# A change to a kernel

A Trainium2 kernel in Tile. Each change is traced through the code before it is run; then its result is given, and at the end why.

## The inputs

From the reference program:

~~~python
D_MODEL = 2048
BATCH = 1
SEQ = 256
DEPTH = 1
MIX_WIDTH = D_MODEL
SSM_WIDTH = MIX_WIDTH // 2
SSM_GROUP = 16
SSM_GROUPS = SSM_WIDTH // SSM_GROUP
SSM_STATE = 64
SGU_WIDTH = MIX_WIDTH - SSM_WIDTH
SGU_HEADS = 8
SGU_HEAD_DIM = SGU_WIDTH // SGU_HEADS
SGU_CHUNK = 128
IN_WIDTH = SSM_WIDTH + 2 * SGU_WIDTH
D_FF = 4 * D_MODEL
EPS = 1e-6
DT_MIN = 1e-3
DT_MAX = 1e-1
kernel_name = "hymba_style_s5_sgu_hybrid_layer"
_first_inputs = setup_inputs
_narrow_inputs = setup_inputs
~~~

The reference program's inputs, by name, type and shape:

~~~text
x: float32 [1, 256, 2048]
norm_mix_g: float32 [1, 2048]
w_in: float32 [1, 2048, 3072]
ssm_a_re: float32 [1, 64, 64]
ssm_a_im: float32 [1, 64, 64]
ssm_b_re: float32 [1, 64, 64, 16]
ssm_b_im: float32 [1, 64, 64, 16]
ssm_c_re: float32 [1, 64, 16, 64]
ssm_c_im: float32 [1, 64, 16, 64]
ssm_d: float32 [1, 64, 16]
ssm_log_dt: float32 [1, 64]
ssm_glu_w: float32 [1, 1024, 1024]
ssm_glu_b: float32 [1, 1024]
sgu_ln_g: float32 [1, 1024]
sgu_ln_b: float32 [1, 1024]
sgu_w: float32 [1, 8, 128, 128]
sgu_b: float32 [1, 8, 128]
out_norm_ssm_g: float32 [1, 1024]
out_norm_sgu_g: float32 [1, 1024]
w_out: float32 [1, 2048, 2048]
norm_mlp_g: float32 [1, 2048]
w_up: float32 [1, 2048, 8192]
w_down: float32 [1, 8192, 2048]
norm_final_g: float32 [2048]
~~~

## The kernel

This version passes the check below.

~~~python
import math
from contextlib import ExitStack
import concourse.bass as bass
import concourse.tile as tile
from concourse import mybir
from concourse.masks import make_identity
from concourse._compat import with_exitstack
F32 = mybir.dt.float32
F32R = mybir.dt.float32r
I32 = mybir.dt.int32
BF16 = mybir.dt.bfloat16
AF = mybir.ActivationFunctionType
ALU = mybir.AluOpType
AX = mybir.AxisListType
PSUM = bass.MemoryType.PSUM
P = 128
D = 2048
S = 256
DFF = 8192
W1024 = 1024
NPAIR = 32
ROUNDS = 4
RP = NPAIR // ROUNDS
T4 = 4
NC4 = S // T4
EPS = 1e-6
MAGIC = 12582912.0
TWO_PI = 2.0 * math.pi
Z_PACE, PACE = 1.8, 4
WARMUPS = 8
def _split3(v):
    import struct
    def top(x, bits):
        m, e = math.frexp(x)
        return math.ldexp(math.floor(m * (1 << bits)) / (1 << bits), e)
    def f32(x):
        return struct.unpack("f", struct.pack("f", x))[0]
    a = top(v, 11)
    b = top(v - a, 11)
    return a, b, f32(v - a - b)
@with_exitstack
def hybrid_layer_kernel(
    ctx: ExitStack,
    tc: tile.TileContext,
    x, norm_mix_g, w_in, a_re, a_im, b_re, b_im, c_re, c_im, ssm_d, log_dt, glu_w, glu_b,
    ln_g, ln_b, sgu_w, sgu_b, ong_ssm, ong_sgu, w_out, norm_mlp_g, w_up, w_down, norm_final_g,
    out,
):
    nc = tc.nc
    V, A, T, G = nc.vector, nc.scalar, nc.tensor, nc.gpsimd
    x = x[0]
    w_in, glu_w, sgu_w, sgu_b = w_in[0], glu_w[0], sgu_w[0], sgu_b[0]
    w_out, w_up, w_down = w_out[0], w_up[0], w_down[0]
    out = out[0]
    const = ctx.enter_context(tc.tile_pool(name="const", bufs=1))
    apool = ctx.enter_context(tc.tile_pool(name="apool", bufs=1))
    blkp = ctx.enter_context(tc.tile_pool(name="blkp", bufs=4))
    dpool = ctx.enter_context(tc.tile_pool(name="dpool", bufs=1, space=bass.MemoryType.DRAM))
    psa = ctx.enter_context(tc.tile_pool(name="psa", bufs=4, space=PSUM))
    psx = ctx.enter_context(tc.tile_pool(name="psx", bufs=1, space=PSUM))
    pss_ = ctx.enter_context(tc.tile_pool(name="pss", bufs=3, space=PSUM))
    wp1 = ctx.enter_context(tc.tile_pool(name="wp1", bufs=3))
    tmpool = ctx.enter_context(tc.tile_pool(name="tmpool", bufs=2))
    front = ExitStack()
    sp = front.enter_context(tc.tile_pool(name="ssmp", bufs=1))
    uid = [0]
    def nm(s):
        uid[0] += 1
        return f"{s}_{uid[0]}"
    def blk(shape, dt=F32, name="blk"):
        return blkp.tile(shape, dt, tag="blk", name=nm(name))
    def acc(shape, name="acc"):
        return psa.tile(shape, F32, tag="acc", name=nm(name))
    def aux(shape, name="aux"):
        return psx.tile(shape, F32, tag="aux", name=nm(name))
    def sx(shape, name="sx"):
        return pss_.tile(shape, F32, tag="sx", name=nm(name))
    def sq2k(shape, tag, bufs, name=None):
        return sp.tile(shape, F32, tag=tag, bufs=bufs, name=nm(name or tag))
    def tmpm(shape, dt=F32, name="tmpm"):
        return tmpool.tile(shape, dt, tag="tmpm", name=nm(name))
    def tmp(shape, name="tmp"):
        return sq2k(shape, "tmp", 4, name)
    def split(hi, lo, src):
        A.activation(hi, src, AF.Copy)
        V.tensor_sub(lo, src, hi.bitcast(F32))
    bg = []
    debt = [-8.0]
    def pump(d):
        debt[0] += d
        while bg and debt[0] > 0:
            try:
                with tc.high_priority(offset=0):
                    c = next(bg[0])
                debt[0] -= c[0] + 0.4 * c[1] + 1 * c[2]
            except StopIteration:
                bg.pop(0)
    def drain_bg():
        while bg:
            pump(1e9)
    KS = 2
    stream = {"pool": wp1, "fine": True, "kd": 2, "raw": 4, "d": 0.0}
    hooks = []
    def wparts(w, k0, nk, c0, places=None):
        wp, kd = stream["pool"], stream["kd"]
        for q in range(0, nk, kd):
            raw = wp.tile([P, kd, 512], F32, tag="raw", bufs=stream["raw"], name=nm("raw"))
            r0_ = (k0 + q) * P
            fine = stream.pop("fine", False)
            step = 1 if fine else kd
            for s in range(0, kd, step):
                nc.sync.dma_start(
                    raw[:, s : s + step],
                    w[r0_ + s * P : r0_ + (s + step) * P, c0 : c0 + 512].rearrange("(k p) c -> p k c", p=P),
                )
                if fine and s == 0:
                    hooks.pop(0)()
            if hooks:
                hooks.pop(0)()
            for s in range(0, kd, KS):
                if places:
                    hi, lo = places[(q + s) // KS]
                else:
                    hi = wp.tile([P, KS, 512], F32R, tag="whi", bufs=3, name=nm("whi"))
                    lo = wp.tile([P, KS, 512], F32R, tag="wlo", bufs=3, name=nm("wlo"))
                if fine:
                    for kk in range(KS):
                        split(hi[:, kk], lo[:, kk], raw[:, s + kk])
                else:
                    split(hi, lo, raw[:, s : s + KS])
                yield q + s, hi, lo
    def block_A(w, k0, nk, c0, act):
        banks = [acc([P, 2, S], "accA") for _ in range(2)]
        for kp0, hi, lo in wparts(w, k0, nk, c0):
            for m in range(4):
                o = banks[m // 2][:, m % 2]
                ms = slice(m * P, m * P + P)
                for kk in range(KS):
                    kp = kp0 + kk
                    xh, xl = act(kp)
                    first = kp == 0 and m % 2 == 0
                    T.matmul(o, hi[:, kk, ms], xh, start=first, stop=False, skip_group_check=True)
                    T.matmul(o, hi[:, kk, ms], xl, start=False, stop=False, skip_group_check=True)
                    T.matmul(o, lo[:, kk, ms], xh, start=False, stop=(kp == nk - 1), skip_group_check=True)
                pump(stream["d"] / 4)
        return banks
    def block_B(w, k0, nk, c0, act):
        banks = [acc([P, 512], "accB") for _ in range(2)]
        for kp0, hi, lo in wparts(w, k0, nk, c0):
            for t in range(2):
                ts_ = slice(t * P, t * P + P)
                for kk in range(KS):
                    kp = kp0 + kk
                    xh, xl = act(kp)
                    T.matmul(banks[t], xh[:, ts_], hi[:, kk], start=(kp == 0), stop=False)
                    T.matmul(banks[t], xh[:, ts_], lo[:, kk], start=False, stop=False)
                    T.matmul(banks[t], xl[:, ts_], hi[:, kk], start=False, stop=(kp == nk - 1))
                    pump(stream["d"] / 4)
        return banks
    xin = [blk([P, D], name="xin") for _ in range(2)]
    gnat = const.tile([16, P], F32, name="gnat")
    vnat = blk([40, P], name="vnat")
    anat = tmp([64, P], "anat")
    ldt_all = tmp([P, 64], "ldt_all")
    dnat = tmp([32, 4, 32], "dnat")
    def load_x(c, n=512):
        cs_ = slice(c, c + n)
        for t in range(2):
            nc.sync.dma_start(xin[t][:, cs_], x[t * P : (t + 1) * P, cs_])
    def load_small():
        nc.sync.dma_start(anat[0:32, :], a_re[0].rearrange("(q g) p -> q (g p)", g=2))
        nc.sync.dma_start(anat[32:64, :], a_im[0].rearrange("(q g) p -> q (g p)", g=2))
        nc.sync.dma_start(ldt_all, log_dt[0].partition_broadcast(P))
    def load_vecs():
        r0 = 0
        for v in (norm_mlp_g, ong_ssm, ong_sgu, glu_b):
            n = v.shape[1] // P
            nc.sync.dma_start(vnat[r0 : r0 + n, :], v[0].rearrange("(k p) -> k p", p=P))
            r0 += n
    nc.sync.dma_start(gnat, norm_mix_g[0].rearrange("(k p) -> k p", p=P))
    load_x(0, 256)
    ident = const.tile([P, P], F32, name="ident")
    make_identity(nc, ident)
    onesm = const.tile([P, P], F32, name="onesm")
    V.memset(onesm, 1.0)
    ones = onesm[:, 0:1]
    halfpi = const.tile([P, 1], F32, name="halfpi")
    V.memset(halfpi, math.pi / 2)
    eps_c = const.tile([P, 1], F32, name="eps_c")
    V.memset(eps_c, EPS)
    warm = const.tile([P, 1], F32, name="warm")
    A.activation(warm, eps_c, AF.Sin)
    vecs = const.tile([P, 56], F32, name="vecs")
    g_mix, g_mlp = vecs[:, 0:16], vecs[:, 16:32]
    g_ssm, g_sgu, gb = vecs[:, 32:40], vecs[:, 40:48], vecs[:, 48:56]
    def rstd_newton(dst, ss, scale, n):
        m = const.tile([P, n], F32, name=nm("rn_m"))
        t1 = const.tile([P, n], F32, name=nm("rn_t"))
        V.tensor_scalar(m, ss, scale, EPS, ALU.mult, ALU.add)
        V.tensor_scalar(dst.bitcast(I32), m.bitcast(I32), 1, None, ALU.logical_shift_right)
        V.tensor_scalar(dst.bitcast(I32), dst.bitcast(I32), -1, 0x5F3759DF, ALU.mult, ALU.add)
        for _ in range(3):
            V.tensor_tensor(t1, dst, dst, ALU.mult)
            V.scalar_tensor_tensor(t1, t1, -0.5, m, ALU.mult, ALU.mult)
            V.scalar_tensor_tensor(dst, t1, 1.5, dst, ALU.add, ALU.mult)
    def rstd_sqrt(dst, ss, scale, n):
        m = const.tile([P, n], F32, name=nm("rq_m"))
        t1 = const.tile([P, n], F32, name=nm("rq_t"))
        A.activation(dst, ss, AF.Sqrt, scale=scale, bias=eps_c)
        V.tensor_scalar(m, ss, scale, EPS, ALU.mult, ALU.add)
        V.reciprocal(dst, dst)
        V.tensor_tensor(t1, dst, dst, ALU.mult)
        V.scalar_tensor_tensor(t1, t1, -0.5, m, ALU.mult, ALU.mult)
        V.scalar_tensor_tensor(dst, t1, 1.5, dst, ALU.add, ALU.mult)
    pwarm = sx([P, P], "pwarm")
    for i in range(WARMUPS):
        T.matmul(pwarm, onesm, onesm, start=True, stop=True)
    def prep_vecs(dst, nat, n):
        pv = aux([P, n], "pv")
        T.transpose(pv, nat, ident[:n, :n])
        V.tensor_copy(dst, pv)
    xT = apool.tile([P, 16, 2, S], F32R, tag="xT", name="xT")
    ssx = const.tile([P, 2, 4], F32, name="ssx")
    rsx = const.tile([P, 2], F32, name="rsx")
    rsB = const.tile([P, S], F32, name="rsB")
    def prep_x(i):
        pt = acc([P, 2, S], "ptx")
        for kk in range(2):
            k = 2 * i + kk
            for t in range(2):
                T.transpose(pt[:, kk, t * P : (t + 1) * P], xin[t][:, k * P : (k + 1) * P], ident)
        for kk in range(2):
            k = 2 * i + kk
            xins[i] = A.activation(xT[:, k, 0], pt[:, kk], AF.Copy, scale=g_mix[:, k : k + 1])
            V.scalar_tensor_tensor(
                xT[:, k, 1], pt[:, kk], g_mix[:, k : k + 1], xT[:, k, 0].bitcast(F32),
                ALU.mult, ALU.subtract,
            )
    xins = {}
    def x_stats(j):
        with tc.issue_after(xins[2 * j + 1].ins):
            for t in range(2):
                junk = tmpm([P, 512], BF16, "junk")
                A.activation(
                    junk, xin[t][:, j * 512 : (j + 1) * 512], AF.Square, accum_out=ssx[:, t, j : j + 1]
                )
    def x_rstd():
        ssx1 = const.tile([P, 2], F32, name="ssx1")
        V.tensor_reduce(ssx1, ssx, AX.X, ALU.add)
        rstd_newton(rsx, ssx1, 1.0 / D, 2)
        prs_ = aux([P, S], "prs")
        for t in range(2):
            dg = tmpm([P, P], F32, "dg")
            V.tensor_scalar(dg, ident, rsx[:, t : t + 1], None, ALU.mult)
            T.matmul(prs_[:, t * P : (t + 1) * P], onesm, dg, start=True, stop=True)
        V.tensor_copy(rsB, prs_)
    def hook(*fs):
        hooks.append(lambda: [f(*a_) for f, *a_ in fs])
    prep_vecs(vecs[:, 0:16], gnat, 16)
    prep_x(0)
    hook((load_x, 256, 256))
    hook((load_x, 512), (prep_x, 1))
    hook((load_x, 1024), (prep_x, 2), (prep_x, 3))
    hook((load_x, 1536), (x_stats, 0))
    hook((load_small,), (prep_x, 4), (prep_x, 5))
    hook((x_stats, 1))
    hook((prep_x, 6), (prep_x, 7), (x_stats, 2))
    hook((x_stats, 3), (x_rstd,))
    hook((load_vecs,))
    for _ in range(3):
        hook()
    hook((prep_vecs, vecs[:, 16:56], vnat, 40))
    def act_xT(k):
        return xT[:, k, 0], xT[:, k, 1]
    Bt = sp.tile([P, 2, NPAIR, 16], F32, name="Bt")
    Ct = sp.tile([P, 2, NPAIR, 16], F32, name="Ct")
    Qb = sp.tile([P, 2, RP, 4, 2, 16], F32, name="Qb")
    Gp = sp.tile([P, RP, 2, 4, 16], F32, name="Gp")
    Tp = sp.tile([P, RP, 2, 4, 16], F32, name="Tp")
    Eg = sp.tile([P, RP, 2, NC4], F32, name="Eg")
    for z in (Qb, Tp, Eg):
        V.memset(z, 0.0)
    id16 = const.tile([32, 16], F32, name="id16")
    V.tensor_tensor(id16, ident[0:32, 0:16], ident[0:32, 16:32], ALU.add)
    gmask = const.tile([32, 2], F32, name="gmask")
    V.tensor_reduce(
        gmask, ident[0:32, 0:32].rearrange("p (g h) -> p g h", g=2), AX.X, ALU.add
    )
    cidx_i = sp.tile([P, NC4], I32, name="cidx_i")
    G.iota(cidx_i, pattern=[[1, NC4]], base=0, channel_multiplier=0)
    cidx = sp.tile([P, NC4], F32, name="cidx")
    G.tensor_copy(cidx, cidx_i)
    def t32(name):
        return sp.tile([P, 32], F32, name=nm(name))
    def s32(tag):
        return sp.tile([P, 32], F32, tag=tag, bufs=2, name=nm(tag))
    lam = sp.tile([P, 2, 32], F32, name="lam")
    lre, lim = lam[:, 0], lam[:, 1]
    dcol, frq, rho4 = t32("dcol"), t32("frq"), t32("rho4")
    chr_ = sp.tile([P, 4, 2, 32], F32, name="chr_")
    chi_ = sp.tile([P, 4, 2, 32], F32, name="chi_")
    def exact_exp(dst, src):
        xc, k, r, k1 = s32("xc"), s32("k"), s32("r"), s32("k1")
        V.tensor_scalar(xc, src, -104.0, 89.5, ALU.max, ALU.min)
        V.tensor_scalar(k, xc, 1.0 / math.log(2.0), MAGIC, ALU.mult, ALU.add)
        V.tensor_scalar(k, k, -MAGIC, None, ALU.add)
        V.scalar_tensor_tensor(r, k, -0.693359375, xc, ALU.mult, ALU.add)
        V.scalar_tensor_tensor(r, k, 2.12194440e-4, r, ALU.mult, ALU.add)
        V.tensor_scalar(dst, r, 1.0 / math.factorial(7), None, ALU.mult)
        for n in range(6, 0, -1):
            V.scalar_tensor_tensor(dst, dst, 1.0 / math.factorial(n), r, ALU.add, ALU.mult)
        V.tensor_scalar(dst, dst, 1.0, None, ALU.add)
        V.tensor_scalar(k1, k, 0.5, MAGIC, ALU.mult, ALU.add)
        V.tensor_scalar(k1, k1, -MAGIC, None, ALU.add)
        V.tensor_sub(k, k, k1)
        for kk in (k1, k):
            ki = sp.tile([P, 32], I32, tag="ki", bufs=2, name=nm("ki"))
            V.tensor_scalar(ki, kk, 127.0, None, ALU.add)
            V.tensor_scalar(ki, ki, 23, None, ALU.logical_shift_left)
            V.tensor_tensor(dst, dst, ki.bitcast(F32), ALU.mult)
    def reduce_mod(dst, src, m):
        c1, c2, c3 = _split3(m)
        n = s32("n")
        V.tensor_scalar(n, src, 1.0 / m, MAGIC, ALU.mult, ALU.add)
        V.tensor_scalar(n, n, -MAGIC, None, ALU.add)
        V.scalar_tensor_tensor(dst, n, -c1, src, ALU.mult, ALU.add)
        V.scalar_tensor_tensor(dst, n, -c2, dst, ALU.mult, ALU.add)
        V.scalar_tensor_tensor(dst, n, -c3, dst, ALU.mult, ALU.add)
    def gen_scalars():
        pa = sx([P, 64], "pa")
        T.transpose(pa, anat, ident[:64, :64])
        V.tensor_copy(lam.rearrange("p a q -> p (a q)"), pa)
        ldt = s32("ldt")
        lv = ldt_all.rearrange("p (q g) -> p q g", g=2)
        for g in range(2):
            V.tensor_copy(ldt[g * 64 : (g + 1) * 64, :], lv[g * 64 : (g + 1) * 64, :, g])
        dt_, er, th, rad, r4 = t32("dt"), t32("er"), t32("th"), t32("rad"), t32("r4")
        sn, cs = t32("sn"), t32("cs")
        exact_exp(dt_, ldt)
        yield 2.0, 0.0, 0.0
        V.tensor_tensor(th, lim, dt_, ALU.mult)
        reduce_mod(rad, th, TWO_PI)
        V.tensor_scalar(rad, rad, 3.1415925, -3.1415925, ALU.min, ALU.max)
        A.activation(sn, rad, AF.Sin)
        A.activation(cs, rad, AF.Abs)
        A.activation(cs, cs, AF.Sin, scale=-1.0, bias=halfpi)
        V.tensor_tensor(er, lre, dt_, ALU.mult)
        exact_exp(er, er)
        yield 2.6, 0.3, 0.0
        reduce_mod(r4, th, math.pi / 2)
        V.tensor_scalar(frq, r4, 2.0 / math.pi, None, ALU.mult)
        V.tensor_tensor(rho4, er, er, ALU.mult)
        V.tensor_tensor(rho4, rho4, rho4, ALU.mult)
        yield 0.8, 0.0, 0.0
        V.tensor_tensor(chr_[:, 0, 1], er, cs, ALU.mult)
        V.tensor_tensor(chi_[:, 0, 1], er, sn, ALU.mult)
        ar, ai = chr_[:, 0, 1], chi_[:, 0, 1]
        nr, den, tq = t32("nr"), t32("den"), t32("tq")
        V.tensor_scalar(nr, ar, -1.0, None, ALU.add)
        V.tensor_tensor(den, lre, lre, ALU.mult)
        V.tensor_tensor(tq, lim, lim, ALU.mult)
        V.tensor_tensor(den, den, tq, ALU.add)
        V.reciprocal(den, den)
        c0r, c0i = chr_[:, 0, 0], chi_[:, 0, 0]
        V.tensor_tensor(c0r, nr, lre, ALU.mult)
        V.tensor_tensor(tq, ai, lim, ALU.mult)
        V.tensor_tensor(c0r, c0r, tq, ALU.add)
        V.tensor_tensor(c0r, c0r, den, ALU.mult)
        V.tensor_tensor(c0i, ai, lre, ALU.mult)
        V.tensor_tensor(tq, nr, lim, ALU.mult)
        V.tensor_tensor(c0i, c0i, tq, ALU.subtract)
        V.tensor_tensor(c0i, c0i, den, ALU.mult)
        yield 1.6, 0.0, 0.0
        arb = ar.unsqueeze(1).to_broadcast([P, 2, 32])
        aib = ai.unsqueeze(1).to_broadcast([P, 2, 32])
        ta = sp.tile([P, 2, 32], F32, name="ta")
        for n in range(1, 4):
            V.tensor_tensor(chr_[:, n], chr_[:, n - 1], arb, ALU.mult)
            V.tensor_tensor(ta, chi_[:, n - 1], aib, ALU.mult)
            V.tensor_tensor(chr_[:, n], chr_[:, n], ta, ALU.subtract)
            V.tensor_tensor(chi_[:, n], chi_[:, n - 1], arb, ALU.mult)
            V.tensor_tensor(ta, chr_[:, n - 1], aib, ALU.mult)
            V.tensor_tensor(chi_[:, n], chi_[:, n], ta, ALU.add)
            yield 0.8, 0.0, 0.0
    def gen_ct():
        for i, src in enumerate((b_re, b_im)):
            nc.sync.dma_start(Bt[:, i], src[0].rearrange("(q g) p h -> (g p) q h", g=2))
        Cn = sp.tile([P, 2, 8, 2, 64], F32, tag="W1", bufs=1, name="Cn")
        for i, src in enumerate((c_re, c_im)):
            for dup in range(2):
                nc.sync.dma_start(
                    Cn[:, i, :, dup, :], src[0].rearrange("(k g) c p -> (g c) k p", g=8)
                )
        for e in range(4):
            nc.sync.dma_start(dnat[:, e, :], ssm_d[0].rearrange("(q g) c -> q (g c)", g=2))
        yield 0.0, 0.0, 0.0
        for i in range(2):
            for h2 in range(2):
                pc = sx([P, 4, P], "pc")
                for k in range(4):
                    T.transpose(pc[:, k], Cn[:, i, h2 * 4 + k].rearrange("p d s -> p (d s)"), ident)
                pcv = pc.rearrange("p k (q g c) -> p k q g c", q=4, g=2)
                for g in range(2):
                    ps_ = slice(g * 64, (g + 1) * 64)
                    A.activation(
                        Ct[ps_, i, h2 * 16 : (h2 + 1) * 16].rearrange("p (k q) c -> p k q c", q=4),
                        pcv[ps_, :, :, g, :], AF.Copy, scale=(1.0 if i == 0 else -1.0),
                    )
                yield 0.0, 0.6, 0.0
        pd = sx([P, 32], "pd")
        T.transpose(pd, dnat.rearrange("q e c -> q (e c)"), ident[:32, :32])
        A.activation(dcol, pd, AF.Copy)
        yield 0.0, 0.1, 0.0
    def cmul(outs, ar_, ai_, br_, bi_, shape, sgn_r, sgn_i):
        for (p1, p2), sg, o in zip((((ar_, br_), (ai_, bi_)), ((ar_, bi_), (ai_, br_))), (sgn_r, sgn_i), outs):
            t1, t2 = tmp(shape), tmp(shape)
            V.tensor_tensor(t1, p1[0], p1[1], ALU.mult)
            yield 0.6, 0.0, 0.0
            V.tensor_tensor(t2, p2[0], p2[1], ALU.mult)
            yield 0.6, 0.0, 0.0
            V.tensor_tensor(o, t1, t2, sg)
            yield 0.6, 0.0, 0.0
    sh = [P, RP, NC4]
    sh4 = [P, RP, 4, 16]
    tabs = {}
    w1s = {}
    qcs, gcs = {}, {}
    def bc_s(ch, which, r):
        prs = slice(r * RP, (r + 1) * RP)
        return ch[:, :, which, prs].rearrange("p n q -> p q n").unsqueeze(3).to_broadcast(sh4)
    def bc_m(m, i, r):
        return m[:, i, r * RP : (r + 1) * RP].unsqueeze(2).to_broadcast(sh4)
    def gen_qprod(r):
        qcs[r] = [sq2k(sh4, "qc", 2) for _ in range(2)]
        yield from cmul(qcs[r], bc_s(chr_, 0, r), bc_s(chi_, 0, r), bc_m(Bt, 0, r), bc_m(Bt, 1, r),
                        sh4, ALU.subtract, ALU.add)
    def gen_qcopy(r):
        for i in range(2):
            for g in range(2):
                ps_ = slice(g * 64, (g + 1) * 64)
                A.activation(Qb[ps_, i, :, :, g, :], qcs[r][i][ps_], AF.Copy)
                yield 0.0, 0.5, 0.0
    def gen_w1(r):
        W1 = sp.tile([P, 2, RP, P], F32, tag="W1", bufs=1, name=nm("W1"))
        w1s[r] = W1
        for i in range(2):
            for h2 in range(2):
                pw = sx([P, 4, P], "pw")
                for k in range(4):
                    T.transpose(
                        pw[:, k], Qb[:, i, h2 * 4 + k].rearrange("p e g h -> p (e g h)"), ident
                    )
                    if k == 1:
                        yield 0.0, 0.0, 0.25
                A.activation(W1[:, i, h2 * 4 : (h2 + 1) * 4], pw, AF.Copy)
                yield 0.0, 0.5, 0.25
    def gen_tab(r):
        prs = slice(r * RP, (r + 1) * RP)
        cosT, sinT, rhoT = (sp.tile(sh, F32, tag=n_, bufs=(1 if n_ == "rhoT" else 2), name=nm(n_)) for n_ in ("cosT", "sinT", "rhoT"))
        tabs[r] = (cosT, sinT, rhoT)
        ph, rnd = tmp(sh, "ph"), tmp(sh, "rnd")
        V.tensor_tensor(
            ph, frq[:, prs].unsqueeze(2).to_broadcast(sh), cidx.unsqueeze(1).to_broadcast(sh), ALU.mult
        )
        yield 0.6, 0.0, 0.0
        V.tensor_scalar(rnd, ph, MAGIC, -MAGIC, ALU.add, ALU.add)
        yield 0.34, 0.0, 0.0
        V.tensor_sub(ph, ph, rnd)
        yield 0.6, 0.0, 0.0
        A.activation(sinT, ph, AF.Sin, scale=6.2831850)
        A.activation(cosT, ph, AF.Abs)
        yield 0.0, 1.0, 0.0
        A.activation(cosT, cosT, AF.Sin, scale=-6.2831850, bias=halfpi)
        A.activation(rhoT, rho4[:, prs].unsqueeze(2).to_broadcast(sh), AF.Copy)
        G.memset(rhoT[:, :, 0:1], 0.0)
        yield 0.0, 1.0, 0.0
    def gen_gprod(r):
        gcs[r] = [sq2k([P, RP, 5, 16], "gc", 2) for _ in range(2)]
        for i in range(2):
            A.activation(gcs[r][i][:, :, 0, :], Ct[:, i, r * RP : (r + 1) * RP], AF.Copy)
        yield 0.0, 0.4, 0.0
        yield from cmul([gcs[r][i][:, :, 1:5, :] for i in range(2)], bc_s(chr_, 1, r), bc_s(chi_, 1, r),
                        bc_m(Ct, 0, r), bc_m(Ct, 1, r), sh4, ALU.add, ALU.subtract)
    def gen_gcopy(r):
        for i in range(2):
            for g in range(2):
                A.activation(
                    Gp[i * 64 : (i + 1) * 64, :, g], gcs[r][i][g * 64 : (g + 1) * 64, :, 1:5, :], AF.Copy
                )
                yield 0.0, 0.5, 0.0
    def gen_k(r):
        prs = slice(r * RP, (r + 1) * RP)
        pk = sx([32, RP, 4, 16], "pk")
        for q in range(RP):
            for i in range(2):
                T.matmul(
                    pk[:, q].rearrange("p d c -> p (d c)"), Qb[:, i, q, 0].rearrange("p g h -> p (g h)"),
                    gcs[r][i][:, q, 0:4].rearrange("p d c -> p (d c)"),
                    start=(i == 0), stop=(i == 1),
                )
            yield 0.0, 0.0, 0.25
        k4 = sq2k([32, RP, 4, 16], "k4", 1)
        dI = tmp([32, RP, 16], "dI")
        A.activation(k4, pk, AF.Copy)
        V.tensor_tensor(
            dI, id16.unsqueeze(1).to_broadcast([32, RP, 16]),
            dcol[0:32, prs].unsqueeze(2).to_broadcast([32, RP, 16]), ALU.mult,
        )
        V.tensor_tensor(k4[:, :, 0], k4[:, :, 0], dI, ALU.add)
        yield 0.4, 0.5, 0.0
        for e in range(4):
            for g in range(2):
                A.activation(
                    Tp[e * 32 : (e + 1) * 32, :, g, 3 - e : 4, :], k4[:, :, 0 : e + 1, :], AF.Copy,
                    scale=gmask[:, g : g + 1],
                )
                yield 0.0, 0.3, 0.0
    zd = dpool.tile([W1024, 4, NC4], F32, name="zd")
    yd = dpool.tile([W1024, 4, NC4], F32, name="yd")
    u2, yTs = {}, {}
    def z_out(r, bank):
        zst = sq2k([P, 2, 4, NC4], "zst", 2)
        V.tensor_tensor(
            zst, bank.rearrange("p m (c j) -> p m j c", j=4),
            rsB.rearrange("p (c j) -> p j c", j=4).unsqueeze(1).to_broadcast([P, 2, 4, NC4]), ALU.mult,
        )
        rows_ = zd[r * 256 : (r + 1) * 256]
        nc.sync.dma_start(rows_.rearrange("(m p) j c -> p m j c", p=P), zst)
        u2[r] = sq2k([P, RP, NC4], "uy", 5, "u2")
        for e in range(4):
            nc.sync.dma_start(
                u2[r][e * 32 : (e + 1) * 32], rows_[:, 3 - e, :].rearrange("(q p) c -> p q c", p=32)
            )
    e63 = slice(0, NC4 - 1)
    pfs = {}
    def gen_f(r):
        pfs[r] = [sx(sh, "pf") for _ in range(2)]
        for q in range(RP):
            for i in range(2):
                T.matmul(pfs[r][i][:, q], w1s[r][:, i, q], u2[r][:, q], start=True, stop=True)
            yield 0.0, 0.0, 0.25
    def gen_rot(r):
        cosT, sinT, rhoT = tabs[r]
        h = [sq2k(sh, "hc", 2) for _ in range(2)]
        yield from cmul(h, cosT, sinT, pfs[r][0], pfs[r][1], sh, ALU.add, ALU.subtract)
        fl = "p q c -> p (q c)"
        for i in range(2):
            V.tensor_tensor_scan(
                h[i].rearrange(fl), rhoT.rearrange(fl), h[i].rearrange(fl), 0.0, ALU.mult, ALU.add
            )
            yield 0.6, 0.0, 0.0
        for i in range(2):
            t1, t2 = tmp([P, RP, NC4 - 1]), tmp([P, RP, NC4 - 1])
            V.tensor_tensor(t1, h[i][:, :, e63], cosT[:, :, e63], ALU.mult)
            yield 0.6, 0.0, 0.0
            V.tensor_tensor(t2, h[1 - i][:, :, e63], sinT[:, :, e63], ALU.mult)
            yield 0.6, 0.0, 0.0
            for g in range(2):
                gs_ = slice(g * 64, (g + 1) * 64)
                V.tensor_tensor(
                    Eg[i * 64 : (i + 1) * 64, :, g, 1:], t1[gs_], t2[gs_],
                    ALU.subtract if i == 0 else ALU.add,
                )
                yield 0.6, 0.0, 0.0
    def gen_y(r):
        py = sx(sh, "py")
        for q in range(RP):
            T.matmul(
                py[:, q], Tp[:, q].rearrange("p g j c -> p (g j c)"), u2[r][:, q],
                start=True, stop=False, skip_group_check=True,
            )
            for g in range(2):
                T.matmul(
                    py[g * 64 : (g + 1) * 64, q], Gp[:, q, g].rearrange("p j c -> p (j c)"), Eg[:, q, g],
                    start=False, stop=True, skip_group_check=True,
                )
            yield 0.0, 0.0, 0.35
        yst = sq2k(sh, "zst", 2, "yst")
        A.activation(yst, py, AF.Gelu_apprx_tanh)
        rows_ = yd[r * 256 : (r + 1) * 256]
        for g in range(2):
            for j in range(4):
                p0 = g * 64 + j * 16
                nc.sync.dma_start(
                    rows_[:, j, :].rearrange("(q g p) c -> g p q c", g=2, p=16)[g], yst[p0 : p0 + 16]
                )
        yTs[r] = sq2k([P, 2, 4, NC4], "uy", 5, "yT")
        nc.sync.dma_start(yTs[r], rows_.rearrange("(m p) j c -> p m j c", p=P))
        yield 0.0, 0.5, 0.0
    def zip_gens(*gens):
        gens = list(gens)
        while gens:
            for g_ in list(gens):
                try:
                    yield next(g_)
                except StopIteration:
                    gens.remove(g_)
    bg += [gen_scalars(), gen_ct(), gen_qprod(0), gen_qcopy(0), gen_w1(0), gen_tab(0), gen_gprod(0),
           gen_gcopy(0), gen_k(0), gen_qprod(1), gen_qcopy(1), gen_tab(1), gen_gprod(1)]
    stream["d"] = Z_PACE
    for n in range(2):
        banks = block_A(w_in, 0, 16, n * 512, act_xT)
        for i, bank in enumerate(banks):
            z_out(n * 2 + i, bank)
    def gen_lane(r):
        if r > 0:
            yield from gen_gcopy(r)
            yield from gen_k(r)
            if r < 3:
                yield from gen_qcopy(r + 1)
                yield from gen_gprod(r + 1)
                yield from gen_tab(r + 1)
        if r < 3:
            yield from gen_w1(r + 1)
        if r < 2:
            yield from gen_qprod(r + 2)
    def gen_rest():
        for r in range(4):
            yield from gen_f(r)
            yield from zip_gens(gen_rot(r), gen_lane(r))
            yield from gen_y(r)
    bg.append(gen_rest())
    stream["d"] = PACE
    lngw = blk([P, 2, W1024], name="lngw")
    nc.sync.dma_start(lngw[:, 0], ln_g[0].partition_broadcast(P))
    wbuf = blk([P, 2, 8, P], name="wbuf")
    wraw = wbuf[:, 0]
    nc.sync.dma_start(wraw, sgu_w.rearrange("h t s -> t h s"))
    G.affine_select(
        out=wraw, in_=wraw, pattern=[[0, 8], [-1, P]], compare_op=ALU.is_ge, fill=0.0,
        base=0, channel_multiplier=1,
    )
    wT = lngw[:, 1].rearrange("p (h t) -> p h t", h=8)
    rows = blk([5, 2, W1024], F32R, name="rows")
    G.memset(rows.bitcast(F32), 1.0)
    brow = wbuf[0:8, 1, 0:3]
    bhi, blo = wbuf[0:8, 1, 3:6].bitcast(F32R), brow.bitcast(F32R)
    nc.sync.dma_start(brow[:, 0], ln_b.rearrange("o (h t) -> (o h) t", h=8))
    nc.sync.dma_start(brow[:, 2], sgu_b)
    vn = blk([P, 2, W1024], name="vn")
    for n in range(2):
        banks = block_B(w_in, 0, 16, 2048 + n * 512, act_xT)
        for t in range(2):
            A.activation(
                vn[:, t, n * 512 : (n + 1) * 512], banks[t], AF.Gelu_apprx_tanh, scale=rsx[:, t : t + 1]
            )
        if n == 0:
            for h2 in range(2):
                pw = aux([P, 4, P], "pwt")
                for h in range(4):
                    T.transpose(pw[:, h], wraw[:, h2 * 4 + h], ident)
                A.activation(wT[:, h2 * 4 : (h2 + 1) * 4], pw, AF.Copy)
            rw = const.tile([P, 8], F32, name="rw")
            rw8 = const.tile([P, 8, 8], F32, name="rw8")
            V.tensor_reduce(rw8, wraw.rearrange("p h (a b) -> p h a b", b=16), AX.X, ALU.add)
            V.tensor_reduce(rw, rw8, AX.X, ALU.add)
            pr = aux([8, P], "pr")
            T.transpose(pr, rw, ident)
            A.activation(brow[:, 1], pr, AF.Copy)
            split(bhi, blo, brow)
            halves = ((bhi, bhi, blo, None, None), (bhi, blo, bhi, bhi, blo))
            for side in range(2):
                for i, half in enumerate(halves[side]):
                    if half is not None:
                        which = 0 if side == 0 else (1 if i < 3 else 2)
                        nc.gpsimd.dma_start(
                            rows[i : i + 1, side].rearrange("o (h t) -> o h t", h=8), half[:, which]
                        )
    def gen_ln():
        for t in range(2):
            st = const.tile([P, 2, 6], F32, name=nm("bnst"))
            for n in range(2):
                V.bn_stats(st[:, n], vn[:, t, n * 512 : (n + 1) * 512])
            mv = const.tile([P, 2], F32, name=nm("bnmv"))
            V.bn_aggr(mv, st)
            rv = const.tile([P, 1], F32, name=nm("bnrs"))
            rstd_newton(rv, mv[:, 1:2], 1.0, 1)
            yield 2.5, 0.0, 0.0
            V.tensor_scalar(vn[:, t], vn[:, t], mv[:, 0:1], rv, ALU.subtract, ALU.mult)
            yield 0.6, 0.0, 0.0
            V.tensor_tensor(vn[:, t], vn[:, t], lngw[:, 0], ALU.mult)
            yield 1.1, 0.0, 0.0
    bg.insert(0, gen_ln())
    uT = blk([P, 8, S], name="uT")
    for n in range(2):
        banks = block_A(w_in, 0, 16, 1024 + n * 512, act_xT)
        for i in range(2):
            m0 = n * 4 + i * 2
            um = uT[:, m0 : m0 + 2]
            V.tensor_tensor(um, banks[i], rsB.unsqueeze(1).to_broadcast([P, 2, S]), ALU.mult)
            A.activation(um, um, AF.Gelu_apprx_tanh)
    hl = apool.tile([P, 2, 8, 2, S], F32R, tag="xT", name="hl")
    yhl, bhl = hl[:, 0], hl[:, 1]
    def rms_stats(sq_of, dst, nm_):
        tot = tmpool.tile([P, 2, S], F32, tag="sqt", bufs=1, name=nm("sqt"))
        sq_of(0, tot)
        for h2 in range(1, 4):
            sq = tmpm([P, 2, S], F32, "sq")
            sq_of(h2, sq)
            V.tensor_tensor(tot, tot, sq, ALU.add)
        V.tensor_tensor(tot[:, 0], tot[:, 0], tot[:, 1], ALU.add)
        pss = aux([P, 2], "pss" + nm_)
        for t in range(2):
            T.matmul(pss[:, t : t + 1], tot[:, 0, t * P : (t + 1) * P], ones, start=True, stop=True)
        V.tensor_copy(dst, pss)
    for h2 in range(4):
        pm = acc([P, 2, S], "pm")
        for hh in range(2):
            h = h2 * 2 + hh
            hs = slice(h * P, (h + 1) * P)
            T.matmul(
                pm[:, hh].rearrange("p (c t) -> p c t", c=2), rows[:, 0, hs],
                rows[:, 1, hs].unsqueeze(1).to_broadcast([5, 2, P]),
                start=True, stop=False, skip_group_check=True,
            )
            for c in range(2):
                T.matmul(
                    pm[:, hh, c * P : (c + 1) * P], vn[:, c, hs], wT[:, h],
                    start=False, stop=True, skip_group_check=True,
                )
        V.tensor_tensor(uT[:, h2 * 2 : h2 * 2 + 2], pm, uT[:, h2 * 2 : h2 * 2 + 2], ALU.mult)
        for hh in range(2):
            h = h2 * 2 + hh
            A.activation(bhl[:, h, 0], uT[:, h], AF.Copy, scale=g_sgu[:, h : h + 1])
            V.scalar_tensor_tensor(
                bhl[:, h, 1], uT[:, h], g_sgu[:, h : h + 1], bhl[:, h, 0].bitcast(F32),
                ALU.mult, ALU.subtract,
            )
    ssb = const.tile([P, 2], F32, name="ssb")
    rsb = const.tile([P, 2], F32, name="rsb")
    rms_stats(lambda h2, sq: A.activation(sq, uT[:, h2 * 2 : h2 * 2 + 2], AF.Square), ssb, "b")
    rstd_newton(rsb, ssb, 1.0 / W1024, 2)
    x2 = []
    for t in range(2):
        xt = blk([P, D], name="x2")
        nc.sync.dma_start(xt, x[t * P : (t + 1) * P, :])
        x2.append(xt)
    def wout_half(kt0, act, rs):
        for n in range(4):
            banks = block_B(w_out, kt0, 8, n * 512, act)
            for t in range(2):
                sl = x2[t][:, n * 512 : (n + 1) * 512]
                V.scalar_tensor_tensor(sl, banks[t], rs[:, t : t + 1], sl, ALU.mult, ALU.add)
            yield n
    for _ in wout_half(8, lambda k: (bhl[:, k, 0], bhl[:, k, 1]), rsb):
        pass
    drain_bg()
    stream["d"] = 0.0
    for r in range(4):
        A.activation(yhl[:, 2 * r : 2 * r + 2, 0], yTs[r].rearrange("p m j c -> p m (j c)"), AF.Copy)
        V.tensor_sub(
            yhl[:, 2 * r : 2 * r + 2, 1], yTs[r].rearrange("p m j c -> p m (j c)"),
            yhl[:, 2 * r : 2 * r + 2, 0].bitcast(F32),
        )
    ahl = [blk([P, 4, 2, S], F32R, name="ahl") for _ in range(2)]
    cj = "p j c -> p c j"
    for n in range(2):
        banks = block_A(glu_w, 0, 8, n * 512, lambda k: (yhl[:, k, 0], yhl[:, k, 1]))
        for i in range(2):
            gt = tmpm([P, 2, 4, NC4], F32, "gt")
            for mm in range(2):
                m = n * 4 + i * 2 + mm
                A.activation(
                    gt[:, mm].rearrange("p j c -> p (j c)"), banks[i][:, mm], AF.Sigmoid,
                    bias=gb[:, m : m + 1],
                )
            yt = yTs[n * 2 + i]
            V.tensor_tensor(yt, yt, gt, ALU.mult)
            for mm in range(2):
                m = n * 4 + i * 2 + mm
                h_, l_ = (
                    ahl[n][:, i * 2 + mm, z].rearrange("p (c j) -> p c j", j=4) for z in range(2)
                )
                src = yt[:, mm].rearrange(cj)
                A.activation(h_, src, AF.Copy, scale=g_ssm[:, m : m + 1])
                V.scalar_tensor_tensor(
                    l_, src, g_ssm[:, m : m + 1], h_.bitcast(F32), ALU.mult, ALU.subtract
                )
    ssa = const.tile([P, 2], F32, name="ssa")
    rsa = const.tile([P, 2], F32, name="rsa")
    def sq_a(h2, sq):
        A.activation(
            sq.rearrange("p m (c j) -> p m c j", j=4), yTs[h2].rearrange("p m j c -> p m c j"), AF.Square
        )
    rms_stats(sq_a, ssa, "a")
    rstd_newton(rsa, ssa, 1.0 / W1024, 2)
    ss2 = const.tile([P, 2, 4], F32, name="ss2")
    x2T = apool.tile([P, 16, 2, S], F32R, tag="xT", name="x2T")
    for n in wout_half(0, lambda k: (ahl[k // 4][:, k % 4, 0], ahl[k // 4][:, k % 4, 1]), rsa):
        for t in range(2):
            junk = tmpm([P, 512], F32, "junk2")
            A.activation(junk, x2[t][:, n * 512 : (n + 1) * 512], AF.Square, accum_out=ss2[:, t, n : n + 1])
        for k2 in range(2):
            pt = sx([P, 2, S], "ptx2")
            for kk in range(2):
                k = n * 4 + k2 * 2 + kk
                for t in range(2):
                    T.transpose(pt[:, kk, t * P : (t + 1) * P], x2[t][:, k * P : (k + 1) * P], ident)
            for kk in range(2):
                k = n * 4 + k2 * 2 + kk
                A.activation(x2T[:, k, 0], pt[:, kk], AF.Copy, scale=g_mlp[:, k : k + 1])
                V.scalar_tensor_tensor(
                    x2T[:, k, 1], pt[:, kk], g_mlp[:, k : k + 1], x2T[:, k, 0].bitcast(F32),
                    ALU.mult, ALU.subtract,
                )
    ss2s = const.tile([P, 2], F32, name="ss2s")
    V.tensor_reduce(ss2s, ss2, AX.X, ALU.add)
    rs2 = const.tile([P, 2], F32, name="rs2")
    rstd_newton(rs2, ss2s, 1.0 / D, 2)
    rs2q = const.tile([P, 2], F32, name="rs2q")
    V.tensor_tensor(rs2q, rs2, rs2, ALU.mult)
    front.close()
    mp = ctx.enter_context(tc.tile_pool(name="mlp", bufs=1))
    gfin = mp.tile([P, D], F32, name="gfin")
    nc.sync.dma_start(gfin, norm_final_g.partition_broadcast(P))
    dacc = mp.tile([P, 2, D], F32, name="dacc")
    ss3 = const.tile([P, 2, 8], F32, name="ss3")
    V.memset(ss3, 0.0)
    def last_add(t, c, cw, bank):
        d_ = dacc[:, t, c : c + cw]
        V.scalar_tensor_tensor(d_, bank, rs2q[:, t : t + 1], d_, ALU.mult, ALU.add)
        junk = mp.tile([P, 512], F32, tag="rl", bufs=2, name=nm("junk3"))
        i = c // 256
        A.activation(junk[:, 0:cw], d_, AF.Square, accum_out=ss3[:, t, i : i + 1])
        if c < D - 512:
            V.tensor_tensor(d_, d_, gfin[:, c : c + cw], ALU.mult)
    def act_x2T(k):
        return x2T[:, k, 0], x2T[:, k, 1]
    NF = 4
    for f in range(NF):
        hT = []
        for cb in range(4):
            banks = block_A(w_up, 0, 16, f * 2048 + cb * 512, act_x2T)
            ht = mp.tile([P, 4, 2, S], F32R, tag="hT", bufs=6, name=nm("hT"))
            for i in range(2):
                rl = mp.tile([P, 2, S], F32, tag="rl", bufs=2, name=nm("rl"))
                sq = mp.tile([P, 2, S], F32, tag="sqm", bufs=2, name=nm("sqm"))
                A.activation(rl, banks[i], AF.Relu)
                V.scalar_tensor_tensor(sq, banks[i], 0.0, rl, ALU.max, ALU.mult)
                A.activation(ht[:, i * 2 : i * 2 + 2, 0], sq, AF.Copy)
                V.tensor_sub(ht[:, i * 2 : i * 2 + 2, 1], sq, ht[:, i * 2 : i * 2 + 2, 0].bitcast(F32))
            hT.append(ht)
        if f == NF - 1:
            for n in range(4):
                for t in range(2):
                    d_ = dacc[:, t, n * 512 : (n + 1) * 512]
                    V.scalar_tensor_tensor(
                        d_, d_, rs2q[:, t : t + 1], x2[t][:, n * 512 : (n + 1) * 512], ALU.mult, ALU.add
                    )
            A.activation(warm, rs2q[:, 0:1], AF.Sqrt)
        def act_h(k):
            return hT[k // 4][:, k % 4, 0], hT[k // 4][:, k % 4, 1]
        for n in range(4 if f < NF - 1 else 3):
            ns = slice(n * 512, (n + 1) * 512)
            banks = block_B(w_down, f * 16, 16, n * 512, act_h)
            for t in range(2):
                d_ = dacc[:, t, ns]
                if f == 0:
                    A.activation(d_, banks[t], AF.Copy)
                elif f < NF - 1:
                    V.tensor_tensor(d_, banks[t], d_, ALU.add)
                else:
                    last_add(t, n * 512, 512, banks[t])
    big = apool.tile([P, 4, 2, KS, 512], F32R, tag="xT", name="wlast")
    spare = [blk([P, 2, KS, 512], F32R, name="wlast") for _ in range(4)]
    places = [spare[i // 2] if i % 2 == 0 else big[:, i // 2] for i in range(8)]
    c0 = D - 512
    parts = list(wparts(w_down, (NF - 1) * 16, 16, c0, [(w_[:, 0], w_[:, 1]) for w_ in places]))
    for t in range(2):
        ts_ = slice(t * P, t * P + P)
        cw = 512 if t == 0 else 256
        for c in range(0, 512, cw):
            bank = acc([P, cw], "accL")
            for kp0, hi, lo in parts:
                for kk in range(KS):
                    kp = kp0 + kk
                    xh, xl = act_h(kp)
                    wh, wl = hi[:, kk, c : c + cw], lo[:, kk, c : c + cw]
                    T.matmul(bank, xh[:, ts_], wh, start=(kp == 0), stop=False)
                    T.matmul(bank, xh[:, ts_], wl, start=False, stop=False)
                    T.matmul(bank, xl[:, ts_], wh, start=False, stop=(kp == 15))
            last_add(t, c0 + c, cw, bank)
        s3 = const.tile([P, 1], F32, name=nm("s3"))
        r3 = const.tile([P, 1], F32, name=nm("r3"))
        V.tensor_reduce(s3, ss3[:, t], AX.X, ALU.add)
        rstd_sqrt(r3, s3, 1.0 / D, 1)
        for n in range(4):
            ns = slice(n * 512, (n + 1) * 512)
            if n == 0:
                V.tensor_scalar(dacc[:, t, ns], dacc[:, t, ns], r3, None, ALU.mult)
            elif n == 3:
                V.scalar_tensor_tensor(dacc[:, t, ns], dacc[:, t, ns], r3, gfin[:, ns], ALU.mult, ALU.mult)
            else:
                A.activation(dacc[:, t, ns], dacc[:, t, ns], AF.Copy, scale=r3)
            nc.sync.dma_start(out[t * P : (t + 1) * P, ns], dacc[:, t, ns])
_INS = ["x", "norm_mix_g", "w_in", "ssm_a_re", "ssm_a_im", "ssm_b_re", "ssm_b_im", "ssm_c_re",
        "ssm_c_im", "ssm_d", "ssm_log_dt", "ssm_glu_w", "ssm_glu_b", "sgu_ln_g", "sgu_ln_b",
        "sgu_w", "sgu_b", "out_norm_ssm_g", "out_norm_sgu_g", "w_out", "norm_mlp_g", "w_up",
        "w_down", "norm_final_g"]
_OUTS = [((1, 256, 2048), "float32")]
def kernel(**inputs):
    import numpy as _np
    import concourse.bacc as _bacc
    import concourse.tile as _tile
    from concourse import mybir as _mybir
    from concourse.bass_utils import run_bass_kernel_spmd as _run
    nc = _bacc.Bacc("TRN2", target_bir_lowering=False, num_devices=1)
    arrays, args = {}, []
    for name in _INS:
        a = _np.ascontiguousarray(inputs[name])
        arrays[f"in_{name}_dram"] = a
        args.append(nc.dram_tensor(f"in_{name}_dram", a.shape, _mybir.dt.from_np(a.dtype), kind="ExternalInput").ap())
    for i, (shape, dtype) in enumerate(_OUTS):
        dt = _mybir.dt.from_np(_np.dtype(dtype))
        args.append(nc.dram_tensor(f"out_{i}_dram", shape, dt, kind="ExternalOutput").ap())
    with _tile.TileContext(nc, schedule_with_timeline_sim=True) as tc:
        hybrid_layer_kernel(tc, *args)
    r = _run(nc, [arrays], core_ids=[0])
    got = tuple(r.results[0][f"out_{i}_dram"] for i in range(len(_OUTS)))
    return got[0]
~~~

## The check

Each version is built for the chip and then run in the instruction-level simulator with its race detector on. The run must end, and the outputs must be finite and agree with the reference within bounds. A version can fail by a data race, a semaphore race, a deadlock, NaN or inf, wrong values, a read of memory that it has not written, or a refusal by the build. The simulator fills memory that was never written with NaN and refuses most reads of bytes that still belong to an earlier tile. Tile gives a tile its slot at its first write; tiles of one tag take their slots in the order in which the code first writes them, while other ready work may be reordered; a deadlock over slots is found when the kernel is built. The race detector takes semaphore waits and drains, with what follows from them, as order. Queue order serves between TensorE's matmuls and transposes, except in the row-tile case below; on another engine it does not order a compute instruction's write after an earlier compute instruction's read, whatever the distance. It also counts as data races, when nothing orders them, two engines on one PSUM bank and 32-partition quadrant, reads included; two matmuls from different row tiles of one tiling mode into one bank and quadrant; and two Pool instructions in which different Q7 cores both read or both write the same 16 partitions, the cores being counted from each operand's start partition. A wait on an engine's compute instruction covers its earlier compute instructions. Most reads of SBUF or PSUM bytes last written under another tensor's name are refused, padding included.

## Change 1, to the kernel above

~~~diff
--- before.py
+++ after.py
@@ -137,11 +137,15 @@
                 ms = slice(m * P, m * P + P)
                 for kk in range(KS):
                     kp = kp0 + kk
-                    xh, xl = act(kp)
+                    xhl = act(kp)
                     first = kp == 0 and m % 2 == 0
-                    T.matmul(o, hi[:, kk, ms], xh, start=first, stop=False, skip_group_check=True)
-                    T.matmul(o, hi[:, kk, ms], xl, start=False, stop=False, skip_group_check=True)
-                    T.matmul(o, lo[:, kk, ms], xh, start=False, stop=(kp == nk - 1), skip_group_check=True)
+                    T.matmul(
+                        o.unsqueeze(1).to_broadcast([P, 2, S]), hi[:, kk, ms], xhl,
+                        start=first, stop=False, skip_group_check=True,
+                    )
+                    T.matmul(
+                        o, lo[:, kk, ms], xhl[:, 0], start=False, stop=(kp == nk - 1), skip_group_check=True
+                    )
                 pump(stream["d"] / 4)
         return banks
     def block_B(w, k0, nk, c0, act):
@@ -599,7 +603,7 @@
            gen_gcopy(0), gen_k(0), gen_qprod(1), gen_qcopy(1), gen_tab(1), gen_gprod(1)]
     stream["d"] = Z_PACE
     for n in range(2):
-        banks = block_A(w_in, 0, 16, n * 512, act_xT)
+        banks = block_A(w_in, 0, 16, n * 512, lambda k: xT[:, k])
         for i, bank in enumerate(banks):
             z_out(n * 2 + i, bank)
     def gen_lane(r):
@@ -683,7 +687,7 @@
     bg.insert(0, gen_ln())
     uT = blk([P, 8, S], name="uT")
     for n in range(2):
-        banks = block_A(w_in, 0, 16, 1024 + n * 512, act_xT)
+        banks = block_A(w_in, 0, 16, 1024 + n * 512, lambda k: xT[:, k])
         for i in range(2):
             m0 = n * 4 + i * 2
             um = uT[:, m0 : m0 + 2]
@@ -755,7 +759,7 @@
     ahl = [blk([P, 4, 2, S], F32R, name="ahl") for _ in range(2)]
     cj = "p j c -> p c j"
     for n in range(2):
-        banks = block_A(glu_w, 0, 8, n * 512, lambda k: (yhl[:, k, 0], yhl[:, k, 1]))
+        banks = block_A(glu_w, 0, 8, n * 512, lambda k: yhl[:, k])
         for i in range(2):
             gt = tmpm([P, 2, 4, NC4], F32, "gt")
             for mm in range(2):
@@ -824,13 +828,11 @@
         A.activation(junk[:, 0:cw], d_, AF.Square, accum_out=ss3[:, t, i : i + 1])
         if c < D - 512:
             V.tensor_tensor(d_, d_, gfin[:, c : c + cw], ALU.mult)
-    def act_x2T(k):
-        return x2T[:, k, 0], x2T[:, k, 1]
     NF = 4
     for f in range(NF):
         hT = []
         for cb in range(4):
-            banks = block_A(w_up, 0, 16, f * 2048 + cb * 512, act_x2T)
+            banks = block_A(w_up, 0, 16, f * 2048 + cb * 512, lambda k: x2T[:, k])
             ht = mp.tile([P, 4, 2, S], F32R, tag="hT", bufs=6, name=nm("hT"))
             for i in range(2):
                 rl = mp.tile([P, 2, S], F32, tag="rl", bufs=2, name=nm("rl"))
~~~

### Trace

1. The hunks, in the diff's order.
- Hunk 1, `block_A`: `act(kp)` now returns one AP `xhl` of shape [P, 2, S]. The two matmuls `hi*xh` and `hi*xl` become one, with output `o.unsqueeze(1).to_broadcast([P, 2, S])` and moving operand `xhl`. The third matmul takes `xhl[:, 0]`. PSUM tag "acc" is touched; no tag, pool or buffer count changes.
- Hunks 2 and 3: the two `w_in` calls pass `lambda k: xT[:, k]`.
- Hunk 4: the `glu_w` call passes `yhl[:, k]`.
- Hunk 5: `act_x2T` is removed and the `w_up` call passes `x2T[:, k]`.

2. Shapes of the new moving operands. `xT` is [P, 16, 2, S], so `xT[:, k]` is [P, 2, 256], contiguous, 512 columns of F32R. `hl` is [P, 2, 8, 2, S], so `yhl = hl[:, 0]` is [P, 8, 2, S] and `yhl[:, k]` is [P, 2, 256]. `x2T` has the shape of `xT`. The Trainium skill (TensorE page) puts the moving maximum at 128×512, and 512 columns meet it exactly. Legal on size.

3. Names. Is a removed name still read? `act_x2T` was used only in the `w_up` call, which is changed. `act_xT` remains defined and is used by `block_B(w_in, ...)`, whose body still unpacks `xh, xl = act(kp)`. `act_h` and the `wout_half` lambdas go to `block_B` and still return pairs. All five `block_A` call sites (z, u, glu, up; the z and u calls sit in loops) now give a single AP. No name dangles.

4. Who writes the bytes of `xhl` before the read? For `xT[:, k]`, `prep_x` writes `xT[:, k, 0]` with the activation and `xT[:, k, 1]` with the scalar_tensor_tensor. The merged matmul waits on both, where formerly the first matmul needed only the ACT half. Both writers are traced before the matmul of that k: hook 2 runs `prep_x(1)` for k = 2, 3 before parts 2 and 3 are consumed, as before. For `yhl`, both halves are written in the loop over r before the glu blocks. For `x2T`, both are written in the `wout_half` loop. Nothing unwritten is read, and no cycle of waits is created, since neither half depends on the removed matmul.

5. Output range. `banks[m // 2]` is [P, 2, 256] fp32, 2048 bytes, one bank. `o` for m = 0 covers bytes 0 to 1023, and for m = 1 bytes 1024 to 2047. The broadcast adds a dim of step 0, count 2, so the instruction emits 512 output columns over 256 addresses. Every address lies inside `o`, so no bank is crossed. Is a step-0 destination refused by the build? The output's partitions still come from dim 0, and the 3-D pattern is expressible. The Trainium skill does not say that a matmul destination may or may not repeat an element; its warning on repeated destinations concerns DMAs. This remains an open risk of refusal, with no printed line deciding it.

6. Values when `start` is False, a middle trip: kp = 5, m = 2. The bits of the 256 columns are set by kp = 0..4. Column j of the first half adds `hi*xh` to address j. Column 256 + j then addresses the same word and, going element by element, adds `hi*xl`. Under the rule in the Trainium skill (PSUM page), a matmul without `first_mm` accumulates where the bit is set, so an in-order stream yields the two-term sum. The revisit is 256 columns later. If instead old data were gathered once for the whole instruction, the first term would be lost; the skill does not describe that case.

7. Values for m = 1, kp = 0. `first = kp == 0 and m % 2 == 0` is False. The start at m = 0 of this bank cleared the bits of the whole 2 KiB bank over the four quadrants. m = 0 only sets columns 0 to 255, so columns 256 to 511 are clear. The first half overwrites and sets the bits; the second half finds them set and adds. Consistent for a stream in order.

8. Values for m = 0, kp = 0, kk = 0. Here `first` is True, so `start=True` covers all 512 emitted columns. Before the change the `hi*xh` matmul had start=True over 256 columns, and `hi*xl` came as a separate matmul with `start=False`, so it was added. Now both halves are in one `first_mm` instruction. Does the second half add to the first? The PSUM page of the Trainium skill describes `first_mm` as clearing the zone's bits first, then setting them for the elements of the destination pattern while overwriting the data directly. The overwrite is a property of the flagged instruction and does not consult the bit. Column j writes `hi*xh`; column 256 + j then overwrites the same word with `hi*xl`. The main product is lost.

9. Size of the loss. For k-tile 0 the surviving contribution is `hi*xl + lo*xh`, both small residues of the split. The `hi*xh` term of 128 of 2048 contraction rows is missing, 1/16 of the sum, in the m = 0 and m = 2 blocks of each `block_A` call. For random data that is about a quarter of the typical magnitude of the value. In the glu call nk = 8, so 1/8 is missing. The affected channels are half of z, half of u, half of the gate and half of the 8192 hidden units. The outputs stay finite: no reciprocal or square root gains a zero or negative argument.

10. Can a later line restore the term? The next matmul is `o, lo[:, kk, ms], xhl[:, 0], start=False`, which only adds the `lo` product. At kk = 1, kp = 1, so `first` is False. No memset seeds the bank, and nothing re-adds the kp = 0 product. The suspicion stands.

11. Races and slots. The matmuls remain on TensorE with K = 128 and full tiles, so there is one row tile. `stop` stays on the `lo` matmul, and bank readers still depend on it. `pump` calls and the order of first writes for tags "acc", "whi" and "wlo" are unchanged. No wait vanishes except those derived from the removed instruction, and the merged one carries them.

12. Weighing. The `first_mm` overwrite at kp = 0 with even m happens on every schedule and gives finite, grossly wrong sums. A refusal of the step-0 destination would come earlier but has no supporting rule. The change survives only if start merely clears bits and each column then follows its own bit, streamed in order. The forecast is wrong values.

Verdict before the run: it gives wrong values (chance of passing: 27 in 100).

### Result

The version was refused by the build.

~~~text
AssertionError: Matmult output 0 (accA_13_158): the access pattern [[512, 128], [0, 2], [1, 256]] ([step, count] pairs, steps in elements) names some elements more than once. No semaphore wait can go between two writes of one instruction, and bass does not define which of them stays (an accumulating DMA loses additions). Name each element once, or split the instruction into several, each waiting for the one before to complete.
  line 919, in kernel: hybrid_layer_kernel(tc, *args)
  line 606, in hybrid_layer_kernel: banks = block_A(w_in, 0, 16, n * 512, lambda k: xT[:, k])
  line 142, in block_A: T.matmul(
~~~

## Trying a fix

The message names the output of the merged matmul at line 142, reached from the first z block at line 606: `[[512, 128], [0, 2], [1, 256]]`. `o.unsqueeze(1).to_broadcast([P, 2, S])` sets off the refusal: its step 0 with count 2 names 256 words twice for 512 moving columns. Step 5 left this open. A repair keeping the merged matmul needs 512 distinct columns, hence one full bank per m, four per block, and a sum of the halves afterwards. Four "acc" banks fill `psa`, while `prep_x`, hooked inside the first block, also takes "acc" and would deadlock; its transposes go to "sx" instead. Folding back into `banks[0]` and `banks[2]` leaves every consumer unchanged, with at most one PSUM input per VectorE add. All five calls share `block_A`.

~~~diff
--- before.py
+++ after.py
@@ -131,22 +131,27 @@
                 yield q + s, hi, lo
     def block_A(w, k0, nk, c0, act):
-        banks = [acc([P, 2, S], "accA") for _ in range(2)]
+        banks = [acc([P, 2, S], "accA") for _ in range(4)]
         for kp0, hi, lo in wparts(w, k0, nk, c0):
             for m in range(4):
-                o = banks[m // 2][:, m % 2]
+                o = banks[m]
                 ms = slice(m * P, m * P + P)
                 for kk in range(KS):
                     kp = kp0 + kk
                     xhl = act(kp)
-                    first = kp == 0 and m % 2 == 0
                     T.matmul(
-                        o.unsqueeze(1).to_broadcast([P, 2, S]), hi[:, kk, ms], xhl,
-                        start=first, stop=False, skip_group_check=True,
+                        o[:, 0], lo[:, kk, ms], xhl[:, 0], start=(kp == 0), stop=False, skip_group_check=True
                     )
                     T.matmul(
-                        o, lo[:, kk, ms], xhl[:, 0], start=False, stop=(kp == nk - 1), skip_group_check=True
+                        o, hi[:, kk, ms], xhl,
+                        start=False, stop=(kp == nk - 1), skip_group_check=True,
                     )
                 pump(stream["d"] / 4)
-        return banks
+        for m in range(0, 4, 2):
+            cross = tmpm([P, 2, S], F32, "cross")
+            for j in range(2):
+                A.activation(cross[:, j], banks[m + j][:, 1], AF.Copy)
+            for j in range(2):
+                V.tensor_tensor(banks[m][:, j], banks[m + j][:, 0], cross[:, j], ALU.add)
+        return [banks[0], banks[2]]
     def block_B(w, k0, nk, c0, act):
         banks = [acc([P, 512], "accB") for _ in range(2)]
@@ -229,5 +234,5 @@
     rsB = const.tile([P, S], F32, name="rsB")
     def prep_x(i):
-        pt = acc([P, 2, S], "ptx")
+        pt = sx([P, 2, S], "ptx")
         for kk in range(2):
             k = 2 * i + kk
~~~

Each output column is now distinct. The `lo` matmul clears the bank's bits; the merged one adds to the first half and overwrites the second at kp = 0, so step 8's loss is closed too. `cross` is 2 KiB in "tmpm", the size already reserved. PSUM stays at 4 + 1 + 3 banks. The main risk is a slot deadlock on "acc" or "sx", but every such tile is evacuated by work that needs no later block. Passing is likely. Chance of passing: 84 in 100.

The patched version passed the check.

The pass confirms that the build takes an output of 512 distinct columns and that the values agree; the patched version was not run on a chip. It cures the fault and keeps the merge in every block. It gives up the two "acc" banks that each `block_A` call left free for the block after it. The try's "All five calls" is false: four call sites are printed. Neither the deadlock it predicts nor the "sx" move was tested alone.

## Why change 1 failed

The message gives the deciding rule: one instruction's output must name each element once, since no semaphore wait can go between two of its writes and which one stays is undefined. The Trainium skill (DMA page) warns of the same for a DMA destination. Before the change, `hi*xh` and `hi*xl` were separate matmuls, and each named its 256 columns once; the second write to a word belonged to a later instruction.

The trace in hindsight. Step 5 reached the deciding line and left it open: "This remains an open risk of refusal, with no printed line deciding it". It set the repeated-destination warning aside as one about DMAs, though its reason, that no semaphore wait can go between two writes of one DMA, fits one matmul that writes an address twice. Step 12 then ranked the refusal below wrong values because it "has no supporting rule".

The fault of step 8, the flagged matmul overwriting `hi*xh` with `hi*xl` at kp = 0, follows from the Trainium skill's account of `first_mm` but was not run, since the build refused the version first. The patched version does not have it: the two products go to different halves of a bank, and the start flag sits on the `lo` matmul before them. Step 3 counts "All five `block_A` call sites"; the code has four, the ones that the step lists.

To carry over. When a change puts a zero-step broadcast on the output of a matmul, count written elements against distinct addresses first: this builder refuses a matmul output that names an element more than once, whatever the accumulate flags would do.
